# A change to a kernel

A Trainium2 kernel in Tile. Each change is traced through the code before it is run; then its result is given, and at the end why.

## The inputs

From the reference program:

~~~python
D_MODEL = 1024
BATCH = 1
SEQ = 1024
DEPTH = 2
N_MIXERS = 3
BLOCK = 128
ROPE_THETA = 500000.0
ROPE_FRAC = 4
EPS = 1e-6
NEG_INF = -1e30
A_HEADS = 8
A_QK_DIM = 128
A_ROPE_DIM = A_QK_DIM // ROPE_FRAC
A_NOPE_DIM = A_QK_DIM - A_ROPE_DIM
A_V_DIM = 128
A_KV_RANK = 256
IDX_HEADS = 16
IDX_DIM = 64
TOPK_MAX = 256
B_HEADS = 16
B_KV_HEADS = 4
B_HEAD_DIM = 64
B_WINDOW = 128
C_HEADS = 8
C_HEAD_DIM = 128
C_BRANCHES = ((128, 1), (512, 4), (2048, 16))
MEM_LEN = 256
MEM_HEADS = 4
MEM_HEAD_DIM = 64
MEM_WIDTH = MEM_HEADS * MEM_HEAD_DIM
D_FF = 2816
CONV_WIDTH = 3
MIX_WIDTH = 1024
OUT_IN = MIX_WIDTH + MEM_WIDTH
A_SPLITS = (A_HEADS * A_QK_DIM, A_KV_RANK, A_ROPE_DIM, IDX_HEADS * IDX_DIM, IDX_DIM, IDX_HEADS, MEM_WIDTH)
B_SPLITS = (B_HEADS * B_HEAD_DIM, B_KV_HEADS * B_HEAD_DIM, B_KV_HEADS * B_HEAD_DIM, MEM_WIDTH)
C_SPLITS = (C_HEADS * C_HEAD_DIM, C_HEADS * C_HEAD_DIM, C_HEADS * C_HEAD_DIM, MEM_WIDTH)
N_A = len(range(0, DEPTH, N_MIXERS))
def setup_inputs(seed: int = 0) -> dict:
    key = jax.random.key(seed)
    ks = iter(jax.random.split(key, 40))
    def w(shape, fan_in):
        return jax.random.normal(next(ks), shape, jnp.float32) * fan_in ** -0.5
    def gain(shape):
        return 1.0 + 0.02 * jax.random.normal(next(ks), shape, jnp.float32)
    x = jax.random.normal(next(ks), (BATCH, SEQ, D_MODEL), jnp.float32)
    mem = jax.random.normal(next(ks), (BATCH, MEM_LEN, D_MODEL), jnp.float32)
    offset = jax.random.randint(next(ks), (BATCH, 1), 0, 4096, dtype=jnp.int32)
    positions = offset + jnp.arange(SEQ, dtype=jnp.int32)[None, :]
    return {
        'x': x, 'mem': mem, 'positions': positions,
        'g_mix': gain((DEPTH, D_MODEL)), 'g_ffn': gain((DEPTH, D_MODEL)),
        'g_mem': gain((D_MODEL,)), 'g_final': gain((D_MODEL,)),
        'w_mem_kv': w((DEPTH, D_MODEL, 2 * MEM_WIDTH), D_MODEL),
        'a_w_in': w((N_A, D_MODEL, sum(A_SPLITS)), D_MODEL),
        'a_kv_norm': gain((N_A, A_KV_RANK)),
        'a_w_uk': w((N_A, A_KV_RANK, A_HEADS, A_NOPE_DIM), A_KV_RANK),
        'a_w_uv': w((N_A, A_KV_RANK, A_HEADS, A_V_DIM), A_KV_RANK),
        'a_w_out': w((N_A, OUT_IN, D_MODEL), OUT_IN),
        'b_w_in': w((N_B, D_MODEL, sum(B_SPLITS)), D_MODEL),
        'b_sinks': 0.5 * jax.random.normal(next(ks), (N_B, B_HEADS), jnp.float32),
        'b_w_out': w((N_B, OUT_IN, D_MODEL), OUT_IN),
        'c_w_in': w((N_C, D_MODEL, sum(C_SPLITS)), D_MODEL),
        'c_w_out': w((N_C, OUT_IN, D_MODEL), OUT_IN),
        'f_w_up': w((DEPTH, D_MODEL, 2 * D_FF), D_MODEL),
        'f_conv_w': w((DEPTH, CONV_WIDTH, D_FF), CONV_WIDTH),
        'f_conv_b': 0.02 * jax.random.normal(next(ks), (DEPTH, D_FF), jnp.float32),
        'f_w_down': w((DEPTH, D_FF, D_MODEL), D_FF),
    }
def setup_inputs(seed=0):
    import zlib
    import numpy as np
    out = dict(_drawn_inputs(seed))
    spreads = {}
    factors = {'g_mix': 3.67,
     'g_ffn': 2.711,
     'g_mem': 8.0,
     'g_final': 7.517,
     'a_kv_norm': 8.0,
     'b_sinks': 64.0,
     'f_conv_b': 3.889}
    for name, (base, spread) in spreads.items():
        noise = np.random.default_rng([zlib.crc32(name.encode()), seed]).standard_normal(out[name].shape)
        drawn = base * np.exp(spread * noise) if base else spread * noise
        out[name] = __import__('jax').numpy.asarray(drawn.astype(out[name].dtype))
    for name, factor in factors.items():
        out[name] = (out[name] * factor).astype(out[name].dtype)
    return out
~~~

## The kernel

This version passes the check below. Parts that the changes do not touch are left out, as marked.

~~~python
from collections import deque
import numpy as np
import concourse.bass as bass
from concourse import mybir
from concourse.masks import make_identity
F32 = mybir.dt.float32
R32 = mybir.dt.float32r
I32 = mybir.dt.int32
AF = mybir.ActivationFunctionType
OP = mybir.AluOpType
AX = mybir.AxisListType
D, T, HT, MEM = 1024, 1024, 512, 256
# ... lines 13 to 24 left out
class _Null:
# ... lines 26 to 29 left out
    def __getitem__(self, i):
        return self
# ... lines 32 to 35 left out
class Weights:
    LOAD, SPLIT = 5, 2
    def __init__(self, t, order):
        self.t, self.order, self.seen = t, order, []
        self.pos = self.loaded = self.ready = 0
        self.raw, self.hl = {}, {}
    def _load(self):
        i = self.loaded
        name, idx = self.order[i]
        src = self.t.a[name][idx]
# ... lines 46 to 50 left out
    def _split(self):
# ... lines 52 to 56 left out
        hi, lo = t.t4(1024, dt=R32), t.t4(1024, dt=R32)
        nc.scalar.copy(hi[:, :w], raw[:, :w])
        nc.gpsimd.tensor_tensor(lo[:, :w], raw[:, :w], hi[:, :w].bitcast(F32), op=OP.subtract)
        self.hl[i] = (hi, lo)
# ... lines 61 to 67 left out
    def get(self, name, idx):
        if self.order is None:
            self.seen.append((name, idx))
# ... lines 71 to 73 left out
        while self.ready <= i:
            self._split()
        self.pos += 1
        self.pump()
# ... lines 78 to 84 stand in the diff
    def __init__(self, nc, pools, a, order):
        self.nc, self.a = nc, a
# ... lines 87 to 92 stand in the diff
    def t2(self, *shape, dt=F32):
        return self.sb.tile([128, *shape], dt, name="t2", tag="t2", bufs=4)
    def st(self, n=8):
        return self.sb.tile([128, 8], F32, name="st", tag="st", bufs=24)[:, :n]
    def psS(self):
        return self.ps.tile([128, 1024], F32, name="pS", tag="S", bufs=2)
    def psB(self):
# ... lines 100 to 106 stand in the diff
                self._advance(b)
    def _advance(self, b):
        try:
            b[2] -= next(b[0])
        except StopIteration:
            self.bg.remove(b)
    def add_bg(self, gen, rate=1.0):
        b = [gen, rate, 0.0]
        self.bg.append(b)
        return b
    def finish_bg(self, *bs):
        for b in bs or list(self.bg):
            while b in self.bg:
                self._advance(b)
    def every(self, steps):
        for s in steps:
            self.tick(s())
# ... lines 124 to 128 left out
    def evac_hl(self, hi, lo, src, scale=1.0):
        nc = self.nc
        if scale == 1.0:
            nc.scalar.copy(hi, src)
            nc.vector.tensor_tensor(lo, src, hi.bitcast(F32), op=OP.subtract)
        else:
            nc.scalar.mul(hi, src, scale)
            nc.vector.scalar_tensor_tensor(lo, src, scale, hi.bitcast(F32), op0=OP.mult, op1=OP.subtract)
    def constants(self):
# ... lines 138 to 160 left out
        self.tri3 = c.tile([128, 128], F32, name="tri3")
# ... lines 162 to 170 left out
    def scratch(self):
        d = self.dr
        self.x_d = [d.tile([128, 8, HT], F32, name=f"x_d{h}") for h in range(2)]
        self.qi_d = d.tile([128, 16, T], F32, name="qi_d")
        self.q_d = d.tile([2, 128, 8, T], F32, name="q_d")
        self.ki_d = d.tile([2, 64, T], F32, name="ki_d")
        self.kr_d = d.tile([2, 32, T], F32, name="kr_d")
        self.qm_d = [d.tile([2, 128, 2, HT], F32, name=f"qm_d{i}") for i in range(4)]
        self.kT_d = [d.tile([128, 2, HT], F32, name=f"kT_d{h}") for h in range(8)]
        self.v_d = [d.tile([2, 128, 4, 256], F32, name=f"v_d{p}") for p in range(4)]
        self.mn_d = d.tile([2, 2, 128, 4, MEM], F32, name="mn_d")
        self.tab_d = d.tile([32, 2, T], F32, name="tab_d")
        self.qB_d = d.tile([128, 16, T], F32, name="qB_d")
        self.kB_d = d.tile([2, 256, T], F32, name="kB_d")
    def rope_tables(self):
# ... lines 186 to 196 left out
        for i in range(2):
# ... lines 198 to 200 left out
            src = ang
# ... lines 202 to 207 left out
        tab = self.t4(2, 256)
# ... lines 209 to 211 left out
    def load_table(self, kind, hf):
        tab = self.t4(2, HT)
        ts = slice(hf * HT, hf * HT + HT)
        for cs in range(2):
            def rows(lo, n, rep, at):
                src = self.tab_d[lo:lo + n, cs, ts]
                if rep > 1:
                    src = src.rearrange("n (o t) -> n o t", o=1).to_broadcast([n, rep, HT])
                self.dma(tab[at:at + n * rep, cs], src)
            if kind == "q32":
                rows(0, 16, 8, 0)
            elif kind == "q16":
                rows(16, 8, 16, 0)
            elif kind == "small":
                rows(0, 16, 1, 0)
                rows(16, 8, 1, 16)
                rows(16, 8, 1, 24)
            else:
                rows(16, 8, 4, 0)
        return tab
# ... lines 232 to 243 left out
        ps, nb = self.psB(), n // 128
# ... lines 245 to 254 left out
        for _ in range(3):
# ... lines 256 to 265 left out
    def norm_apply(self, rb, x, gain, per, out):
        nc = self.nc
        for i, xp in enumerate(x):
            h = self.t4(1024).rearrange("p (k n) -> p k n", k=per)
            hi = self.t4(1024, dt=R32).rearrange("p (k n) -> p k n", k=per)
            lo = self.t4(1024, dt=R32).rearrange("p (k n) -> p k n", k=per)
# ... lines 272 to 283 left out
    def norm(self, x, gain, out, wait=0):
        acc = None
        yield wait
        for xp in x:
            acc = self.norm_add(acc, xp.rearrange("p k n -> p (k n)"))
            yield 1200
        yield from self.norm_tail(acc, x, gain, out)
    def proj(self, out, unit, h, n0=0, n=HT):
# ... lines 292 to 298 left out
    def pair(self, name, j0, h, n0=0):
        S = self.psS().rearrange("p (j t) -> p j t", j=2)
        for e in range(2):
            self.proj(S[:, e, n0:], self.w.get(name, j0 + e), h, n0, HT - n0)
        return S[:, :, n0:]
    def rope_pair(self, S, tab, n0, scale):
        nc, n = self.nc, HT - n0
        tab = tab[:, :, n0:]
        t1, t2 = self.t4(2, HT)[:, :, n0:], self.t4(2, HT)[:, :, n0:]
        for e in range(2):
            nc.vector.tensor_tensor(t1[:, e], S[:, e], tab[:, 0], op=OP.mult)
        nc.vector.tensor_tensor(t2[:, 0], S[:, 1], tab[:, 1], op=OP.mult)
        nc.vector.tensor_tensor(t2[:, 1], S[:, 0], tab[:, 1], op=OP.mult)
        nc.vector.tensor_tensor(t1[:, 0], t1[:, 0], t2[:, 0], op=OP.subtract)
        nc.vector.tensor_tensor(t1[:, 1], t1[:, 1], t2[:, 1], op=OP.add)
        if scale != 1.0:
# ... lines 315 to 321 stand in the diff
            self.nc.gpsimd.tensor_tensor(lo, src, hi.bitcast(F32), op=OP.subtract)
# ... lines 323 to 330 stand in the diff
        nc.scalar.copy(sm, S)
        x2 = self.t2(HT)
        nc.scalar.copy(x2[0:32], S[32:64])
        t1, t2 = self.t4(2, HT), self.t4(2, HT)
        R = slice(0, rows)
        nc.vector.tensor_tensor(t1[R, 0], sm[R], tab[R, 0], op=OP.mult)
        nc.vector.tensor_tensor(t1[R, 1], x2[R], tab[R, 0], op=OP.mult)
        nc.gpsimd.tensor_tensor(t2[R, 0], x2[R], tab[R, 1], op=OP.mult)
# ... lines 339 to 344 left out
        self.evac_hl(zh[64:128], zl[64:128], sm[64:128])
        return sm, [(rh, zh), (rl, zl)]
    def store_qmem(self, S, slot):
        nc = self.nc
        ev, od = self.t4(2, HT, dt=R32), self.t4(2, HT, dt=R32)
        nc.scalar.mul(ev[0:64], S[0:64], 0.125)
        nc.scalar.mul(od[64:128], S[64:128], 0.125)
        nc.vector.scalar_tensor_tensor(ev[64:128], S[0:64], 0.125, ev[0:64].bitcast(F32),
# ... lines 353 to 360 stand in the diff
            m = self.t4(4, MEM)
            self.dma(m, self.a["mem"][:, 4 * i:4 * i + 4])
            mt.append(m)
# ... lines 364 to 370 left out
    def mem_kv(self, l):
        nc, mn = self.nc, self.mn
        def hl(k, cols=slice(None)):
            return mn[k // 4][0][:, k % 4, cols], mn[k // 4][1][:, k % 4, cols]
        khh, kll = self.t4(4, MEM, dt=R32), self.t4(4, MEM, dt=R32)
        for f in range(2):
            u = self.w.get("mem_kv", 4 * l + f)
            S = self.psB()
# ... lines 379 to 392 stand in the diff
        for b in range(2):
            S = self.psB()
            for k in range(8):
                cs = slice((k % 4) * 256, (k % 4) * 256 + 256)
                u = us[k // 4]
                self.mm3(S[:, :256], hl(k, slice(b * 128, b * 128 + 128)), (u[0][:, cs], u[1][:, cs]),
                         k == 0, k == 7)
            self.evac_hl(v[:, 0, b], v[:, 1, b], S[:, :256])
            yield 2600
        self.mkv = (khh, kll, v)
    def mem_units(self, slot):
        nc, box = self.nc, {}
        def first(qd, unit):
            if not box:
# ... lines 407 to 415 stand in the diff
                    q = box["q"][hd % 2][:, hd // 2, blk * 128:blk * 128 + 128]
                    nc.tensor.matmul(S[:, hd], q, khh[:, hd], start=True, stop=False)
# ... lines 418 to 426 stand in the diff
                                         accum_out=l[:, hd:hd + 1])
                nc.vector.reciprocal(r, l)
                for hd in range(4):
                    nc.gpsimd.tensor_scalar(Pt[:, hd], Pt[:, hd], r[:, hd:hd + 1], 1.0, op0=OP.mult, op1=OP.mult)
                unit.P.append(Pt)
                yield 0
        def second(qd, unit):
            v, pts = box["kv"][2], []
# ... lines 435 to 441 stand in the diff
                        for b in range(2):
                            nc.tensor.transpose(Tp[:, m * 256 + b * 128:m * 256 + b * 128 + 128],
                                                unit.P[b][:, hd, m * 128:m * 128 + 128], self.ident)
# ... lines 445 to 452 stand in the diff
                        self.mm3(Dp[:, :256], (v[:, 0, m, cs], v[:, 1, m, cs]),
                                 (pts[h0][:, 0, m], pts[h0][:, 1, m]), m == 0, m == 1)
                    rows = slice((h0 % 2) * 64, (h0 % 2) * 64 + 64)
# ... lines 456 to 462 stand in the diff
        def step(d):
            if not box:
                box.append([self.w.get(name, 2 * c + i) for i in range(2)])
            us, o = box[0], get_o()
            Dp = self.psB()
            ds = slice(d * 128, d * 128 + 128)
            for f in range(2):
                self.mm3(Dp, (us[f][0][:, ds], us[f][1][:, ds]), (o[0][:, f], o[1][:, f]), f == 0, f == 1)
            xd = x[d // 2][:, d % 2]
            nc.vector.tensor_tensor(xd, xd, Dp, op=OP.add)
            if final:
                final(d)
            return 1300
        return [lambda d=d: step(d) for d in range(8)]
    def ffn(self, l, halves, done=None):
# ... lines 478 to 523 left out
        def down(c):
            us = [self.w.get(f"down{l}", 2 * c + i) for i in range(2)]
            for hf, x, h, hook in halves:
                gh, gl = G.pop((hf, c))
                for dp in range(4):
                    S = self.psS().rearrange("p (k t) -> p k t", k=2)
# ... lines 530 to 546 left out
    def win_a(self, hf, h):
        nc = self.nc
# ... lines 549 to 565 stand in the diff
            for b in range(4):
                nc.tensor.transpose(Tp[:, b * 128:b * 128 + 128], sm[:, b * 128:b * 128 + 128], self.ident)
            nc.scalar.mul(self.wtok[:, 4 * hf:4 * hf + 4], Tp.rearrange("p (b f) -> p b f", b=4)[:, :, 64:80],
                          1.0 / 32)
# ... lines 570 to 581 stand in the diff
        nc.scalar.copy(cf, S)
        def latent_norm():
# ... lines 584 to 586 left out
            rb = yield from self.norm_scale(acc, 2, HT, 256)
            out = []
# ... lines 589 to 602 stand in the diff
            self.ki = [self.t4(T, dt=R32) for _ in range(2)]
# ... lines 604 to 618 stand in the diff
                for i in range(2):
                    for p, (s0, s1) in zip(Sp, pieces):
                        nc.tensor.matmul(p[:, :s1 - s0], q[:, e], self.ki[i][:, s0:s1], start=i == 0, stop=i == 1)
                tmp = self.t4(1024)
                for p, (s0, s1) in zip(Sp, pieces):
                    nc.scalar.activation(tmp[:, s0:s1], p[:, :s1 - s0], AF.Relu)
                wv = self.wtok[:, blk, hd:hd + 1]
                if hd == 0:
                    nc.vector.tensor_scalar(work[:, :n], tmp[:, :n], wv, 1.0, op0=OP.mult, op1=OP.mult)
# ... lines 628 to 635 stand in the diff
            for b in blks:
# ... lines 637 to 651 stand in the diff
        for i in range(n):
            queue.extend(arrivals.get(i, ()))
            upto = min([k for k in arrivals if k > i] + [n])
            quota = -(-len(queue) // (upto - i))
            gens = []
# ... lines 657 to 662 stand in the diff
                    ns = next(g, None)
                    if ns is None:
                        gens.remove(g)
                    else:
                        self.tick(ns)
                if quota > 0:
                    quota -= 1
                    self.tick(queue.popleft()())
            for _ in range(quota):
                self.tick(queue.popleft()())
        while queue:
            self.tick(queue.popleft()())
    def attn_a(self, hf, x, mem, final):
        nc = self.nc
        kT, V, oT, Q = {}, {}, {}, {}
        ts = slice(hf * HT, hf * HT + HT)
        cn = self.cn[hf]
        def kv_steps(p):
            box = []
            def kstep(e):
                if not box:
                    u = self.w.get("ukv", p)
                    box.append(u)
# ... lines 686 to 707 stand in the diff
                Dp = self.psB().rearrange("p (b v) -> p b v", b=2)
                for b in range(2):
                    bs = slice((2 * b2 + b) * 128, (2 * b2 + b) * 128 + 128)
                    for c in range(2):
                        us = slice(c * 448 + 192, c * 448 + 448)
                        self.mm3(Dp[:, b], (cn[0][:, c, bs], cn[1][:, c, bs]), (u[0][:, us], u[1][:, us]),
                                 c == 0, c == 1)
                vv = V[p][hf]
# ... lines 716 to 722 stand in the diff
            unit.P, sts = [], []
            for bb in range(2):
                blk = 4 * hf + 2 * qd + bb
                n = (blk + 1) * 128
                S = self.psS()
                q = [Q[hd][:, i, (2 * qd + bb) * 128:(2 * qd + bb) * 128 + 128] for i in range(2)]
                pieces = [(0, min(n, 512))] + ([(512, n)] if n > 512 else [])
                for i, (qi, ki) in enumerate(((0, 0), (0, 1), (1, 0))):
                    for c, (s0, s1) in enumerate(pieces):
                        nc.tensor.matmul(S[:, s0:s1], q[qi], kT[hd][c][:, ki, :s1 - s0], start=i == 0, stop=i == 2)
                mask = self.work[blk][:, :n] if blk > 1 else self.m01[:, 128 * (1 - blk):]
                Pt = self.t4(1024)
                st = self.st(3)
                nc.vector.tensor_tensor_reduce(Pt[:, :n], S[:, :n], mask, -A_SCALE, 3e38, op0=OP.add, op1=OP.min,
# ... lines 737 to 743 stand in the diff
                nc.vector.reciprocal(st[:, 2:3], st[:, 1:2])
                nc.gpsimd.tensor_scalar(Pt[:, :n], Pt[:, :n], st[:, 2:3], 1.0, op0=OP.mult, op1=OP.mult)
                yield 0
        def second(p, hd, qd, unit):
            if p not in oT:
                oT[p] = (self.t4(2, HT, dt=R32), self.t4(2, HT, dt=R32))
            i1 = 4 * hf + 2 * qd + 1
# ... lines 751 to 757 stand in the diff
                    at = 0
                    for j in (2 * c, 2 * c + 1):
                        for b in range(2):
                            if j == i1 and b == 0:
                                continue
                            nc.tensor.transpose(Tp[:, at:at + 128], unit.P[b][:, j * 128:j * 128 + 128], self.ident)
# ... lines 764 to 782 stand in the diff
        self.every(kv_steps(0))
        units = list(mem[0])
        m = len(units)
        units += [Unit(first, second, p, 2 * p + e, qd) for p in range(4) for e in range(2) for qd in range(2)]
        lag = 2
        arrivals = {m + lag: self.wout_steps("a_out", 4, mem[1], x, None)}
# ... lines 789 to 795 left out
    def win_b(self, hf, h):
        nc = self.nc
        ts = slice(hf * HT, hf * HT + HT)
        tab = self.load_table("q16", hf)
        tabk = self.load_table("k16", hf)
        S = self.pair("b_in", 0, h)
        sm, parts = self.rotated_rows(S[:, 0], tabk, 32)
        kh, kl = self.t2(HT, dt=R32), self.t2(HT, dt=R32)
# ... lines 804 to 820 stand in the diff
        for b2 in range(2):
            Dp = self.psB().rearrange("p (b v) -> p b v", b=2)
            for b in range(2):
                bs = slice((2 * b2 + b) * 128, (2 * b2 + b) * 128 + 128)
                for k in range(8):
                    cs = slice((k % 4) * 256, (k % 4) * 256 + 256)
# ... lines 827 to 829 left out
                self.tick(2600)
            self.evac_hl(vh[:, 2 * b2:2 * b2 + 2], vl[:, 2 * b2:2 * b2 + 2], Dp)
        def qd(hl, j):
            return self.qB_d[hl * 64 + j * 8:hl * 64 + j * 8 + 8].rearrange("i h t -> (i h) t")[:, ts]
# ... lines 834 to 849 stand in the diff
            blk = 4 * hf + i
            lo = 128 if blk == 0 else 0
            S = self.psS().rearrange("p (h m) -> p h m", h=4)
            k0 = (blk - 1) * 128 + lo
            for e in range(4):
                q = Q[g][e // 2][:, e % 2, i * 128:i * 128 + 128]
                for hl in range(2):
                    nc.tensor.matmul(S[:, e, lo:], q, self.kB[hl][g][:, k0:k0 + 256 - lo], start=hl == 0, stop=hl == 1)
            Pt = unit.P = self.t4(4, 256)
            nm, l, r, es = self.st(4), self.st(4), self.st(4), self.st(4)
# ... lines 860 to 874 left out
        def second(g, i, unit):
            blk = 4 * hf + i
# ... lines 877 to 879 left out
            pts = {}
            for m in parts:
# ... lines 882 to 884 left out
                pt = pts[m] = self.t4(2, HT, dt=R32)
                self.evac_hl(pt[:, 0], pt[:, 1], Tp)
            yield 880
            Op = self.psB()
            for m in parts:
                kb = blk - 1 + m
                vv = self.vB[kb // 4]
                vs = (slice(None), kb % 4, slice(g * 64, g * 64 + 64))
# ... lines 893 to 912 stand in the diff
            t = self.t4(2, HT)
            self.dma(t, src[:, 2 * i:2 * i + 2])
            x.append(t)
        return x
    def store_x(self, x, dst):
        for i in range(4):
            self.dma(dst[:, 2 * i:2 * i + 2], x[i])
    def final_sq(self, x):
        box = [None]
        def hook(d):
            if d % 2:
                box[0] = self.norm_add(box[0], x[d // 2].rearrange("p k n -> p (k n)"))
        return box, hook
    def run(self):
        nc, a = self.nc, self.a
        self.cn, self.work, self.vB = {}, {}, {}
# ... lines 929 to 932 left out
        mem = self.mem_norm()
        next(mem)
        x0 = self.load_x(a["x"][0])
# ... lines 936 to 939 left out
        for _ in rope:
            pass
        for _ in mem:
            pass
        h0, h1 = [], []
        b0 = self.add_bg(self.norm(x0, g[:, 0], h0))
        for ns in self.mem_kv(0):
            self.tick(ns)
        for i, t in enumerate(self.mn):
            for e in range(2):
                self.dma(self.mn_d[i, e], t[e].bitcast(F32))
# ... lines 951 to 971 stand in the diff
            last = self.attn_a(hf, x, mem, hook)
            h = []
            if hf == 0:
                mem = self.mem_units(1)
                units = mem[0]
                fill = [lambda u=u: u.first() for u in units] + [lambda u=u: u.second() for u in units]
# ... lines 978 to 992 left out
            mem = ([], mem[1])
            if hf == 1:
                del self.mn
                hB0, x0 = [], self.load_x(self.x_d[0])
                bn = self.add_bg(self.norm(x0, g[:, 1], hB0, 20000))
            acc, hook = self.final_sq(x)
            self.ffn(0, [(hf, x, h, hook)])
            if hf == 0:
                self.finish_bg(late)
                self.store_x(x, self.x_d[0])
        self.finish_bg(bn)
        del h
        x1, hB1 = x, []
        b1 = self.add_bg(self.norm_tail(acc[0], x1, g[:, 1], hB1))
        self.win_b(0, hB0)
# ... lines 1008 to 1022 stand in the diff
        self.finish_bg(b0)
        b1 = self.add_bg(self.norm_tail(acc1[0], x1, g[:, 4], h1))
        f0, hook0 = self.final_sq(x0)
        f1, hook1 = self.final_sq(x1)
        fin = {0: (x0, f0), 1: (x1, f1)}
        self.ffn(1, [(0, x0, h0, hook0), (1, x1, LazyList(h1, lambda: self.finish_bg(b1)), hook1)],
                 lambda hf: self.add_bg(self.final_norm(hf, fin[hf][0], fin[hf][1][0])))
        self.finish_bg()
    def final_norm(self, hf, x, acc):
# ... lines 1032 to 1034 left out
        for i in range(4):
# ... lines 1036 to 1039 left out
            self.dma(self.a["out"][hf][:, 2 * i:2 * i + 2], o)
            yield 1200
    @staticmethod
# ... lines 1043 to 1048 stand in the diff
    def __getitem__(self, i):
        self.complete()
        return self.items[i]
# ... lines 1052 to 1056 left out
            tc.tile_pool(name="ps", bufs=1, space=bass.MemoryType.PSUM) as ps, \
# ... lines 1058 to 1069 left out
def _pack(i):
    q0, c0, kr0, qi0, ki0, w0, qm0 = 0, 1024, 1280, 1312, 2336, 2400, 2416
    small = [kr0 + i_ for i_ in range(16)] + [ki0 + i_ for i_ in range(8)] + [-1] * 8
# ... lines 1073 to 1129 left out
~~~

## The check

Each version is built for the chip and then run in the instruction-level simulator with its race detector on. The run must end, and the outputs must be finite and agree with the reference within bounds. A version can fail by a data race, a semaphore race, a deadlock, NaN or inf, wrong values, a read of memory that it has not written, or a refusal by the build. The simulator fills memory that was never written with NaN and refuses most reads of bytes that still belong to an earlier tile. Tile gives a tile its slot at its first write; tiles of one tag take their slots in the order in which the code first writes them, while other ready work may be reordered; a deadlock over slots is found when the kernel is built.

## Change 1, to the kernel above

~~~diff
--- before.py
+++ after.py
@@ -78,7 +78,7 @@
         return self.hl.pop(i)
 class Unit:
     def __init__(self, first, second, *args):
-        self.P = None
+        self.P = self.before = None
         self.first = lambda: first(*args, self)
         self.second = lambda: second(*args, self)
 class Trunk:
@@ -87,6 +87,8 @@
         self.sb, self.cst, self.ps, self.dr = pools
         self.w = Weights(self, order)
         self.bg = []
+        self.clock = 0.0
+        self.pending = deque()
     def t4(self, *shape, dt=F32):
         return self.sb.tile([128, *shape], dt, name="t4", tag="t4", bufs=self.N_T4)
     N_T4 = 47
@@ -100,7 +102,22 @@
         return self.ps.tile([128, 512], F32, name="pB", tag="B", bufs=4)
     def dma(self, out, in_):
         self.nc.sync.dma_start(out, in_)
+    def store(self, key, dst, src):
+        self.pending.append((self.clock + self.DEFER, key, dst, src))
+    DEFER = 4000
+    def flush(self, key):
+        n = max((i + 1 for i, p in enumerate(self.pending) if p[1] == key), default=0)
+        for _ in range(n):
+            _, _, dst, src = self.pending.popleft()
+            self.dma(dst, src)
+    def load(self, key, dst, src):
+        self.flush(key)
+        self.dma(dst, src)
     def tick(self, ns):
+        self.clock += ns
+        while self.pending and self.pending[0][0] <= self.clock:
+            _, _, dst, src = self.pending.popleft()
+            self.dma(dst, src)
         for b in list(self.bg):
             b[2] += ns * b[1]
             while b[2] > 0 and b in self.bg:
@@ -315,7 +332,7 @@
             nc.scalar.mul(t2, t1, scale)
             return t2
         return t1
-    def store_hl(self, src, dst, scale=1.0, in_sbuf=False):
+    def store_hl(self, key, src, dst, scale=1.0, in_sbuf=False):
         hi, lo = self.t4(2, HT, dt=R32)[:, :, :src.shape[-1]], self.t4(2, HT, dt=R32)[:, :, :src.shape[-1]]
         if in_sbuf:
             self.nc.scalar.copy(hi, src)
@@ -323,8 +340,8 @@
         else:
             self.evac_hl(hi, lo, src, scale)
         for e in range(2):
-            self.dma(dst(0, e), hi[:, e].bitcast(F32))
-            self.dma(dst(1, e), lo[:, e].bitcast(F32))
+            self.store(key, dst(0, e), hi[:, e].bitcast(F32))
+            self.store(key, dst(1, e), lo[:, e].bitcast(F32))
     def rotated_rows(self, S, tab, rows):
         nc = self.nc
         sm = self.t2(HT)
@@ -353,8 +370,8 @@
                                        op0=OP.mult, op1=OP.subtract)
         nc.vector.scalar_tensor_tensor(od[0:64], S[64:128], 0.125, od[64:128].bitcast(F32),
                                        op0=OP.mult, op1=OP.subtract)
-        self.dma(self.qm_d[slot][0], ev.bitcast(F32))
-        self.dma(self.qm_d[slot][1], od.bitcast(F32))
+        self.store(("qm", slot), self.qm_d[slot][0], ev.bitcast(F32))
+        self.store(("qm", slot), self.qm_d[slot][1], od.bitcast(F32))
     def mem_norm(self):
         mt = []
         for i in range(2):
@@ -379,14 +396,14 @@
             for k in range(8):
                 ks = slice(k * 128, k * 128 + 128)
                 self.mm3(S[:, :MEM], (u[0][:, ks], u[1][:, ks]), hl(k), k == 0, k == 7)
+            own = [slice(0, 64), slice(64, 128)]
             for e in range(2):
-                own = slice(64 * e, 64 * e + 64)
-                oth = slice(64 - 64 * e, 128 - 64 * e)
-                hd = 2 * f + e
-                nc.scalar.copy(khh[own, hd], S[own, :MEM])
-                nc.scalar.copy(khh[oth, hd], S[own, :MEM])
-                nc.vector.tensor_tensor(kll[own, hd], S[own, :MEM], khh[own, hd].bitcast(F32), op=OP.subtract)
-                nc.vector.tensor_tensor(kll[oth, hd], S[own, :MEM], khh[own, hd].bitcast(F32), op=OP.subtract)
+                for rows in own:
+                    nc.scalar.copy(khh[rows, 2 * f + e], S[own[e], :MEM])
+            for e in range(2):
+                for rows in own:
+                    nc.vector.tensor_tensor(kll[rows, 2 * f + e], S[own[e], :MEM],
+                                            khh[own[e], 2 * f + e].bitcast(F32), op=OP.subtract)
             yield 2600
         us = [self.w.get("mem_kv", 4 * l + 2 + i) for i in range(2)]
         v = self.t4(2, 2, MEM, dt=R32)
@@ -407,9 +424,9 @@
                 box["kv"] = self.mkv
                 box["q"] = [self.t4(2, HT, dt=R32) for _ in range(2)]
                 for e in range(2):
-                    self.dma(box["q"][e].bitcast(F32), self.qm_d[slot][e])
+                    self.load(("qm", slot), box["q"][e].bitcast(F32), self.qm_d[slot][e])
             khh, kll, v = box["kv"]
-            unit.P, sts = [], []
+            unit.P = []
             for blk in (2 * qd, 2 * qd + 1):
                 S = self.psS().rearrange("p (h m) -> p h m", h=4)
                 for hd in range(4):
@@ -418,9 +435,7 @@
                     nc.tensor.matmul(S[:, hd], q, kll[:, hd], start=False, stop=True)
                 nm, l, r = self.st(4), self.st(4), self.st(4)
                 nc.vector.tensor_reduce(nm, S, axis=AX.X, op=OP.max, negate=True)
-                sts.append((S, nm, l, r))
                 yield 900
-            for S, nm, l, r in sts:
                 Pt = self.t4(4, MEM)
                 for hd in range(4):
                     nc.scalar.activation(Pt[:, hd], S[:, hd], AF.Exp, bias=nm[:, hd:hd + 1],
@@ -435,7 +450,7 @@
             if "o" not in box:
                 box["o"] = (self.t4(2, HT, dt=R32), self.t4(2, HT, dt=R32))
             oh, ol = box["o"]
-            for hd in range(5):
+            for hd in range(6):
                 if hd < 4:
                     Tp = self.psB()
                     for m in range(2):
@@ -445,8 +460,8 @@
                     pt = self.t4(2, 2, 256, dt=R32)
                     self.evac_hl(pt[:, 0], pt[:, 1], Tp.rearrange("p (m q) -> p m q", m=2))
                     pts.append(pt)
-                if hd > 0:
-                    h0 = hd - 1
+                if hd > 1:
+                    h0 = hd - 2
                     Dp = self.psB()
                     cs = slice((h0 // 2) * 128, (h0 // 2) * 128 + 128)
                     for m in range(2):
@@ -456,7 +471,7 @@
                     os_ = (rows, h0 // 2, slice(qd * 256, qd * 256 + 256))
                     self.evac_hl(oh[os_], ol[os_], Dp[rows, :256])
                 if hd:
-                    yield 1540 if hd == 1 else 1100
+                    yield 1100
         return [Unit(first, second, qd) for qd in range(2)], lambda: box["o"]
     def wout_steps(self, name, c, get_o, x, final):
         nc, box = self.nc, []
@@ -549,17 +564,17 @@
         n0 = 256 if hf == 0 else 0
         ts = slice(hf * HT, hf * HT + HT)
         tq = slice(hf * HT + n0, hf * HT + HT)
+        tab, tabq = self.load_table("small", hf), self.load_table("q16", hf)
         S = self.psS()
         self.proj(S[:, :HT], self.w.get("a_in", 0), h)
-        tab = self.load_table("small", hf)
         sm, parts = self.rotated_rows(S[:, :HT], tab, 32)
         for hl, (r, z) in enumerate(parts):
             r, z = r.bitcast(F32), z.bitcast(F32)
-            self.dma(self.kr_d[hl, 0:16, ts], r[0:16, 0])
-            self.dma(self.kr_d[hl, 16:32, ts], r[0:16, 1])
-            self.dma(self.ki_d[hl, 0:8, ts], r[16:24, 0])
-            self.dma(self.ki_d[hl, 8:16, ts], r[16:24, 1])
-            self.dma(self.ki_d[hl, 16:64, ts], z[80:128])
+            self.store("kr", self.kr_d[hl, 0:16, ts], r[0:16, 0])
+            self.store("kr", self.kr_d[hl, 16:32, ts], r[0:16, 1])
+            self.store("ki", self.ki_d[hl, 0:8, ts], r[16:24, 0])
+            self.store("ki", self.ki_d[hl, 8:16, ts], r[16:24, 1])
+            self.store("ki", self.ki_d[hl, 16:64, ts], z[80:128])
         def weights_of_heads():
             yield 6000
             Tp = self.psB()
@@ -570,12 +585,16 @@
         wt = self.add_bg(weights_of_heads())
         def qi(hl, j):
             return self.qi_d[hl * 64 + j * 8:hl * 64 + j * 8 + 8].rearrange("i h t -> (i h) t")[:, tq]
-        tab = self.load_table("q16", hf)
+        if hf == 0:
+            self.store_qmem(self.pair("a_in", 19, h), hf)
+            yield
         for j in range(0, 8, 2):
             S = self.pair("a_in", 1 + j, h, n0)
-            src = self.rope_pair(S, tab, n0, 1.0) if j == 0 else S
-            self.store_hl(src, lambda hl, e: qi(hl, j + e), in_sbuf=j == 0)
-        self.load_kidx(hf)
+            src = self.rope_pair(S, tabq, n0, 1.0) if j == 0 else S
+            self.store_hl("qi", src, lambda hl, e: qi(hl, j + e), in_sbuf=j == 0)
+            if j == 0:
+                self.load_kidx(hf)
+        tab = self.load_table("q32", hf)
         yield
         S = self.pair("a_in", 9, h)
         cf = self.t4(2, HT)
@@ -589,14 +608,13 @@
             yield from self.norm_apply(rb, [cf], self.kvg, 2, out)
             self.cn[hf] = out[0]
         cb = self.add_bg(latent_norm())
-        tab = self.load_table("q32", hf)
         for j in (6, 0, 2, 4):
             S = self.pair("a_in", 11 + j, h)
             src = self.rope_pair(S, tab, 0, 1.0) if j == 6 else S
-            self.store_hl(src, lambda hl, e: self.q_d[hl, (j + e) * 16:(j + e) * 16 + 16]
+            self.store_hl("q", src, lambda hl, e: self.q_d[hl, (j + e) * 16:(j + e) * 16 + 16]
                           .rearrange("i h t -> (i h) t")[:, ts], in_sbuf=j == 6)
-        S = self.pair("a_in", 19, h)
-        self.store_qmem(S, hf)
+        if hf == 1:
+            self.store_qmem(self.pair("a_in", 19, h), hf)
         self.finish_bg(wt, cb)
     def load_kidx(self, hf):
         if hf == 0:
@@ -604,15 +622,23 @@
         ts = slice(hf * HT, hf * HT + HT)
         for hl in range(2):
             for dup in range(2):
-                self.dma(self.ki[hl][64 * dup:64 * dup + 64, ts].bitcast(F32), self.ki_d[hl, :, ts])
-    def indexer(self, blk):
-        nc, n = self.nc, (blk + 1) * 128
-        pieces = [(0, min(n, 512))] + ([(512, n)] if n > 512 else [])
-        work = self.t4(1024)
-        self.work[blk] = work
-        for g in range(2):
-            q = self.t4(8, 128, dt=R32)
-            self.dma(q.bitcast(F32), self.qi_d[:, 8 * g:8 * g + 8, blk * 128:blk * 128 + 128])
+                self.load("ki", self.ki[hl][64 * dup:64 * dup + 64, ts].bitcast(F32), self.ki_d[hl, :, ts])
+    def load_qidx(self, blk, g):
+        q = self.t4(8, 128, dt=R32)
+        self.load("qi", q.bitcast(F32), self.qi_d[:, 8 * g:8 * g + 8, blk * 128:blk * 128 + 128])
+        return q
+    def indexer(self, blks):
+        nc = self.nc
+        todo = [(b, g) for b in blks for g in range(2)]
+        q = self.load_qidx(*todo[0])
+        yield 3000
+        for k, (blk, g) in enumerate(todo):
+            nxt = self.load_qidx(*todo[k + 1]) if k + 1 < len(todo) else None
+            n = (blk + 1) * 128
+            pieces = [(0, min(n, 512))] + ([(512, n)] if n > 512 else [])
+            if g == 0:
+                self.work[blk] = self.t4(1024)
+            work = self.work[blk]
             for e in range(8):
                 hd = 8 * g + e
                 Sp = [self.psB() for _ in pieces]
@@ -628,8 +654,10 @@
                 else:
                     nc.vector.scalar_tensor_tensor(work[:, :n], tmp[:, :n], wv, work[:, :n], op0=OP.mult, op1=OP.add)
                 yield 2 * 0.42 * n
-        dg = work[:, blk * 128:n]
-        nc.vector.tensor_tensor(dg, dg, self.tri3, op=OP.add)
+            if g:
+                dg = work[:, blk * 128:n]
+                nc.vector.tensor_tensor(dg, dg, self.tri3, op=OP.add)
+            q = nxt
     def topk(self, blks):
         nc = self.nc
         for _ in range(TOPK // 8):
@@ -637,15 +665,13 @@
                 wk = self.work[b][:, :(b + 1) * 128]
                 m8 = self.sb.tile([128, 8], F32, name="m8", tag="m8", bufs=4)
                 nc.vector.max(m8, wk)
+                yield 1.05 * (b + 1) * 128 + 70
                 nc.vector.match_replace(wk, m8, wk, -3.4e38)
-                yield 2 * (1.05 * (b + 1) * 128 + 70)
+                yield 1.05 * (b + 1) * 128 + 70
         for b in blks:
             wk = self.work[b][:, :(b + 1) * 128]
             nc.vector.tensor_scalar(wk, wk, -3.2e38, NEG, op0=OP.is_gt, op1=OP.mult)
             yield 600
-    def index_bg(self, blks):
-        for b in blks:
-            yield from self.indexer(b)
     def pipeline(self, units, lag, arrivals):
         n = len(units) + lag
         queue = deque()
@@ -657,6 +683,8 @@
             if i >= lag:
                 gens.append(units[i - lag].second())
             if i < len(units):
+                if units[i].before:
+                    units[i].before()
                 gens.append(units[i].first())
             while gens:
                 for g in list(gens):
@@ -686,22 +714,22 @@
                     V[p] = [(self.t4(4, 256, dt=R32), self.t4(4, 256, dt=R32)) for _ in range(hf + 1)]
                     if hf:
                         for i in range(2):
-                            self.dma(V[p][0][i].bitcast(F32), self.v_d[p][i])
+                            self.load("v", V[p][0][i].bitcast(F32), self.v_d[p][i])
                 u, hd = box[0], 2 * p + e
                 kT[hd] = [self.t4(2, HT, dt=R32) for _ in range(hf + 1)]
                 q = Q[hd] = self.t4(2, HT, dt=R32)
-                self.dma(q.bitcast(F32), self.q_d[:, :, hd, ts].rearrange("l p t -> p l t"))
+                self.load("q", q.bitcast(F32), self.q_d[:, :, hd, ts].rearrange("l p t -> p l t"))
                 if hf:
-                    self.dma(kT[hd][0].bitcast(F32), self.kT_d[hd])
+                    self.load("kT", kT[hd][0].bitcast(F32), self.kT_d[hd])
                 kt = kT[hd][hf]
-                self.dma(kt[96:128].bitcast(F32), self.kr_d[:, :, ts].rearrange("l p t -> p l t"))
+                self.load("kr", kt[96:128].bitcast(F32), self.kr_d[:, :, ts].rearrange("l p t -> p l t"))
                 Dp = self.psB()
                 for c in range(2):
                     us = slice(c * 448 + e * 96, c * 448 + e * 96 + 96)
                     self.mm3(Dp[0:96], (u[0][:, us], u[1][:, us]), (cn[0][:, c], cn[1][:, c]), c == 0, c == 1)
                 self.evac_hl(kt[0:96, 0], kt[0:96, 1], Dp[0:96])
                 if not hf:
-                    self.dma(self.kT_d[hd], kt.bitcast(F32))
+                    self.store("kT", self.kT_d[hd], kt.bitcast(F32))
                 return 1300
             def vstep(b2):
                 u = box[0]
@@ -716,7 +744,7 @@
                 self.evac_hl(vv[0][:, 2 * b2:2 * b2 + 2], vv[1][:, 2 * b2:2 * b2 + 2], Dp)
                 if not hf and b2 == 1:
                     for i in range(2):
-                        self.dma(self.v_d[p][i], vv[i].bitcast(F32))
+                        self.store("v", self.v_d[p][i], vv[i].bitcast(F32))
                 return 1300
             return [lambda: kstep(0), lambda: vstep(0), lambda: vstep(1), lambda: kstep(1)]
         def first(p, hd, qd, unit):
@@ -737,7 +765,8 @@
                                                accum_out=st[:, 0:1])
                 unit.P.append(Pt)
                 sts.append((st, n))
-                yield 1.3 * n
+                self.tick(1.3 * n)
+            yield 0
             for Pt, (st, n) in zip(unit.P, sts):
                 nc.scalar.activation(Pt[:, :n], Pt[:, :n], AF.Exp, bias=st[:, 0:1], scale=-1.0,
                                      accum_out=st[:, 1:2])
@@ -751,7 +780,7 @@
             nch = (i1 + 1) // 2
             pts = {}
             Op = None
-            for c in range(nch + 1):
+            for c in range(nch + 2):
                 if c < nch:
                     Tp = self.psB()
                     w = 384 if c == nch - 1 else 512
@@ -764,19 +793,21 @@
                             at += 128
                     pt = pts[c] = self.t4(2, HT, dt=R32)
                     self.evac_hl(pt[:, 0, :w], pt[:, 1, :w], Tp[:, :w])
-                if c > 0:
+                if c == 0:
+                    continue
+                if c > 1:
                     if Op is None:
                         Op = self.psB()
-                    pt = pts.pop(c - 1)
+                    pt = pts.pop(c - 2)
                     for e in range(2):
-                        j = 2 * (c - 1) + e
+                        j = 2 * (c - 2) + e
                         vv = V[p][j // 4]
                         vs = (slice(None), j % 4, slice((hd % 2) * 128, (hd % 2) * 128 + 128))
                         o = Op[:, 128:256] if j == i1 else Op[:, :256]
                         ps = slice(256 * e, 256 * e + (128 if j == i1 else 256))
                         self.mm3(o, (vv[0][vs], vv[1][vs]), (pt[:, 0, ps], pt[:, 1, ps]), j == 0, j == i1)
-                if 0 < c < nch:
-                    yield 1500 if c == 1 else 1080
+                if c < nch + 1:
+                    yield 870 if c == 1 else 1080
             os_ = (slice(None), hd % 2, slice(qd * 256, qd * 256 + 256))
             self.evac_hl(oT[p][0][os_], oT[p][1][os_], Op[:, :256])
             yield 650
@@ -804,17 +835,17 @@
         self.evac_hl(kh, kl, S[:, 1])
         for hl, (r, z) in enumerate(parts):
             r, z = r.bitcast(F32), z.bitcast(F32)
-            self.dma(self.kB_d[hl, 0:32, ts], r[0:32, 0])
-            self.dma(self.kB_d[hl, 32:64, ts], r[0:32, 1])
-            self.dma(self.kB_d[hl, 64:128, ts], z[64:128])
-            self.dma(self.kB_d[hl, 128:256, ts], (kh, kl)[hl].bitcast(F32))
+            self.store("kB", self.kB_d[hl, 0:32, ts], r[0:32, 0])
+            self.store("kB", self.kB_d[hl, 32:64, ts], r[0:32, 1])
+            self.store("kB", self.kB_d[hl, 64:128, ts], z[64:128])
+            self.store("kB", self.kB_d[hl, 128:256, ts], (kh, kl)[hl].bitcast(F32))
         if hf == 0:
             self.kB = [[self.t4(T, dt=R32) for _ in range(4)] for _ in range(2)]
         for hl in range(2):
             kd = self.kB_d[hl].rearrange("(d g) t -> d g t", g=4)
             for g in range(4):
                 for dup in range(2):
-                    self.dma(self.kB[hl][g][64 * dup:64 * dup + 64, ts].bitcast(F32), kd[:, g, ts])
+                    self.load("kB", self.kB[hl][g][64 * dup:64 * dup + 64, ts].bitcast(F32), kd[:, g, ts])
         us = [self.w.get("b_in", 2 + i) for i in range(2)]
         vh, vl = self.t4(4, 256, dt=R32), self.t4(4, 256, dt=R32)
         self.vB[hf] = (vh, vl)
@@ -834,16 +865,16 @@
         for j in range(0, 8, 2):
             S = self.pair("b_in", 4 + j, h)
             src = self.rope_pair(S, tab, 0, 0.125) if j == 0 else S
-            self.store_hl(src, lambda hl, e: qd(hl, j + e), 0.125, in_sbuf=j == 0)
+            self.store_hl("qB", src, lambda hl, e: qd(hl, j + e), 0.125, in_sbuf=j == 0)
         S = self.pair("b_in", 12, h)
         self.store_qmem(S, 2 + hf)
-    def attn_b(self, hf, x, mem, final):
+    def attn_b(self, hf, x, final):
         nc = self.nc
         Q, oT = {}, {}
         def load_q(g):
             q = Q[g] = [self.t4(2, HT, dt=R32) for _ in range(2)]
             for e in range(2):
-                self.dma(q[e].bitcast(F32), self.qB_d[:, 4 * g + 2 * e:4 * g + 2 * e + 2, hf * HT:hf * HT + HT])
+                self.load("qB", q[e].bitcast(F32), self.qB_d[:, 4 * g + 2 * e:4 * g + 2 * e + 2, hf * HT:hf * HT + HT])
         def first(g, i, unit):
             if i == 0 and g < 3:
                 load_q(g + 1)
@@ -893,20 +924,15 @@
                 self.mm3(Op[0:64], (vv[0][vs], vv[1][vs]), (pts[m][:, 0], pts[m][:, 1]), m == parts[0], m == 1)
             oh, ol = oT[g]
             O4 = Op[0:64].rearrange("p (f e q) -> p f e q", f=2, e=2)
+            os_ = [(slice(64 * e, 64 * e + 64), slice(None), slice(i * 128, i * 128 + 128)) for e in range(2)]
             for e in range(2):
-                os_ = (slice(64 * e, 64 * e + 64), slice(None), slice(i * 128, i * 128 + 128))
-                self.evac_hl(oh[os_], ol[os_], O4[:, :, e])
+                nc.scalar.copy(oh[os_[e]], O4[:, :, e])
+            for e in range(2):
+                nc.vector.tensor_tensor(ol[os_[e]], O4[:, :, e], oh[os_[e]].bitcast(F32), op=OP.subtract)
             yield 1300
-        load_q(0)
-        units = list(mem[0])
-        m = len(units)
-        units += [Unit(first, second, g, i) for g in range(4) for i in range(4)]
-        lag = 2
-        arrivals = {m + lag: self.wout_steps("b_out", 4, mem[1], x, None)}
-        for g in range(3):
-            arrivals[m + 4 * g + 4 + lag] = self.wout_steps("b_out", g, lambda g=g: oT[g], x, None)
-        self.pipeline(units, lag, arrivals)
-        return self.wout_steps("b_out", 3, lambda: oT[3], x, final)
+        units = [Unit(first, second, g, i) for g in range(4) for i in range(4)]
+        outs = [self.wout_steps("b_out", g, lambda g=g: oT[g], x, final if g == 3 else None) for g in range(4)]
+        return units, outs, load_q
     def load_x(self, src):
         x = []
         for i in range(4):
@@ -951,21 +977,26 @@
         del self.mn
         self.finish_bg(b0)
         del x0
-        b1 = self.add_bg(self.norm(self.load_x(a["x"][1]), g[:, 0], h1, 6000))
-        for _ in self.win_a(0, h0):
+        x1 = self.load_x(a["x"][1])
+        mem = self.mem_units(0)
+        w = self.win_a(0, h0)
+        next(w)
+        bm = self.add_bg(self.chain([f for u in mem[0] for f in (u.first, u.second)]), 0.5)
+        b1 = self.add_bg(self.norm(x1, g[:, 0], h1, 15000))
+        for _ in w:
             pass
-        self.finish_bg(b1)
-        del h0
+        self.finish_bg(b1, bm)
+        del h0, x1
         def early():
-            yield from self.index_bg((2, 3))
+            yield from self.indexer((2, 3))
             yield from self.topk((2, 3))
         e = [self.add_bg(early(), 0.9)]
         for _ in self.win_a(1, h1):
-            e.append(self.add_bg(self.index_bg((4, 5, 6, 7)), 0.7))
+            e.append(self.add_bg(self.indexer((4, 5, 6, 7)), 0.7))
         self.finish_bg(*e)
         del h1
         late = self.add_bg(self.topk((4, 5, 6, 7)), 0.55)
-        mem = self.mem_units(0)
+        mem = ([], mem[1])
         for hf in range(2):
             x = self.load_x(a["x"][hf])
             acc, hook = self.final_sq(x)
@@ -1008,15 +1039,29 @@
         self.finish_bg(b1)
         self.store_x(x1, self.x_d[1])
         del hB0, x1, x
+        mem = self.mem_units(2)
+        bm = self.add_bg(self.chain([f for u in mem[0] for f in (u.first, u.second)]), 0.5)
         self.win_b(1, hB1)
+        self.finish_bg(bm)
         del hB1
         nc.vector.tensor_scalar(self.nsink, self.sink, -1.0, 1.0, op0=OP.mult, op1=OP.mult)
-        acc0, hook = self.final_sq(x0)
-        last = self.attn_b(0, x0, self.mem_units(2), hook)
-        x1 = self.load_x(self.x_d[1])
-        self.every(last)
-        acc1, hook = self.final_sq(x1)
-        last = self.attn_b(1, x1, self.mem_units(3), hook)
+        acc0, hook0 = self.final_sq(x0)
+        u0, outs0, lq0 = self.attn_b(0, x0, hook0)
+        lq0(0)
+        x1 = LazyX(lambda: self.load_x(self.x_d[1]))
+        acc1, hook1 = self.final_sq(x1)
+        u1, outs1, lq1 = self.attn_b(1, x1, hook1)
+        mem1 = self.mem_units(3)
+        mem1[0][0].before = lambda: lq1(0)
+        lag = 2
+        arrivals = {2: self.wout_steps("b_out", 4, mem[1], x0, None),
+                    16 + 4: self.wout_steps("b_out", 4, mem1[1], x1, None)}
+        for c in range(4):
+            arrivals[4 * c + 4 + lag + (c == 3)] = outs0[c]
+            if c < 3:
+                arrivals[18 + 4 * c + 4 + lag + (c == 2)] = outs1[c]
+        self.pipeline(u0 + mem1[0] + u1, lag, arrivals)
+        last = outs1[3]
         h0, h1 = [], []
         b0 = self.add_bg(self.norm_tail(acc0[0], x0, g[:, 4], h0, 0))
         self.every(last)
@@ -1043,6 +1088,15 @@
     def chain(fns):
         for f in fns:
             yield from f()
+class LazyX:
+    def __init__(self, load):
+        self.load, self.x = load, None
+    def __getitem__(self, i):
+        if self.x is None:
+            self.x = self.load()
+        return self.x[i]
+    def __iter__(self):
+        return iter([self[i] for i in range(4)])
 class LazyList:
     def __init__(self, items, complete):
         self.items, self.complete = items, complete
~~~

### Trace

1. Diff, in order.
- `Unit`: adds `before`.
- `Trunk`: adds `clock` and `pending`; `store`/`flush`/`load` defer DRAM stores by 4000 ns of `tick` time.
- `store_hl`, `store_qmem`, `win_a`, `kv_steps`, `win_b`: stores go through keys "qi", "q", ("qm", slot), "kr", "ki", "kT", "v", "kB", "qB".
- `mem_kv`: copies and subtractions regrouped.
- `mem_units`: one S tile at a time; value products lag two heads.
- `win_a`: `a_in` 19 moved first for hf 0 with an extra `yield`; tables and `load_kidx` moved.
- `indexer`: takes a list and prefetches q. `topk`: splits its yields.
- `pipeline`: calls `before`. `attn_a`: `tick` inside `first`, chunk lag two.
- `attn_b`: returns units; `run` joins both halves in one pipeline, runs memory units in the background and adds `LazyX`.

2. Can a DRAM load be issued before its deferred store? `flush` takes `n` as one past the last pending entry with the key and pops that many from the left, so every match goes out first. The printed readers are `load_qidx` ("qi"), `load_kidx` ("ki"), `kstep` ("q", "kT", "kr"), `kv_steps` ("v"), `win_b` ("kB"), `load_q` ("qB") and memory `first` (("qm", slot)). Each names the key of its store. `x_d`, `mn_d` and `tab_d` keep direct DMAs. The Trainium skill says two DMAs through one engine are unordered without a semaphore; once store precedes load in the code, Tile adds that wait from the DRAM tile's history. Closed.

3. Does a deferred store read a source that has changed or lost its slot? `hi`, `lo`, `ev`, `od`, `r`, `z`, `kt` and `vv` are not rewritten in printed lines after their stores are queued. `vv` is queued at `b2 == 1`, after both halves are evacuated. `pending` holds views, and the tile's release depends on all accessors, so the late store keeps the slot. The store itself needs no later t4 allocation. The destination lambda is evaluated inside `store_hl` at once, so the loop's `j` is right.

4. `win_a` generator trips. For hf 0: store slot 0, `yield`, the qi loop, `yield`, the rest. `run` does `next(w)`, adds `bm`, then drains `w`; ("qm", 0) is already queued when `first` loads. For hf 1 the first yield is inside `if hf == 0`, so there is one yield and the indexer for blocks 4 to 7 is added once. All four qi pairs and `load_kidx(1)` precede it. Blocks 2 and 3 need q columns 256..511 and `ki` 0..511, both stored by hf 0.

5. `indexer` prefetch: `todo` for (2, 3) is (2,0),(2,1),(3,0),(3,1). Trip 0 uses the first q, loads (2,1), and allocates `work[2]`; `hd == 0` writes it before any read. Trip 1 has g=1, reuses `work[2]`, and adds `tri3` over 256:384. The last trip has `nxt = None`. `topk` starts afterwards. Splitting its yield leaves `m8` live between `max` and `match_replace`; two generators at most, four buffers.

6. Memory `second`, hd 0..5: pts appended at 0..3; at hd=2 head 0 is consumed, at hd=5 head 3. All four heads are covered and `rows` comes from `h0`. In `attn_a.second` with nch=1: c=0 transposes and continues, c=1 yields, c=2 consumes `pts.pop(0)`. With nch=4 the chunks 0..3 are consumed at c=2..5. j runs 0..i1, so start and stop are intact.

7. PSUM S has two slots. Can a background S held across `yield 900` block the main code? The main projection holds one S through `pair` and evacuates it before the next pair; the background now holds one. In code order at most two are alive, so a third write only needs a release written earlier. The old two-S list would not have fitted here; its removal is what makes this hold. Tag B: `Tp` and `Dp` are evacuated before each yield in memory `second`, and indexer pieces are consumed in the step. `attn_a` holds only `Op` across yields. No bank cycle.

8. `attn_a.first` calls `self.tick` within a generator. It is run by `pipeline`, not from `bg`, so no generator is re-entered. `yield 0` is not None, so it is not removed early.

9. Joined `attn_b` pipeline: units 0..15, memory 16..17, second half 18..33, n=36. Unit 3 finishes its `second` at i=5, and `outs0[0]` arrives at 6. Unit 15 finishes at 17, `outs0[3]` at 19 with quota covering all 8 steps before 20. Memory seconds run at 18 and 19; their output arrives at 20. `outs1[0]` arrives at 24, after unit 21 at 23; `outs1[2]` at 33, after unit 29 at 31. Keys 2, 6, 10, 14, 19, 20, 24, 28, 33 are distinct. `before` at i=16 loads `Q[0]` of the second half, before unit 18. `hook0` fills `acc0` in `outs0[3]`, before `norm_tail`; `hook1` fills `acc1` through `last`.

10. `LazyX` supplies `__getitem__` and `__iter__`; `x[d // 2][:, d % 2]` and `enumerate(x)` work. The store to `x_d[1]` precedes the lazy load.

11. t4 slots: 47. The tightest new place is `win_b(1)` with `bm`. Live: `x0` 4, `hB1` 8, `kB` 8, `vB` 4, `mkv` 3, giving 27. Weights, read from LOAD 5 and SPLIT 2: about 3 raw, 4 split and 4 held in `us`, giving 11. Memory: q 2, P 2, o 2, pts 2 and briefly 3. With one table this reaches 47 or 48 if all coincide. They need not: at rate 0.5, with a pair near 10.4 µs, hd=3 (three pts) falls near background time 4.0 µs, before the V phase at about 5.2; unit 1's third pt falls near 10.2 µs, at the last V tick, after `us` is spent. The exact pump is in left-out lines, so this stays a tight count without a shown cycle.

12. New operands: `mem_kv` and `attn_b` keep the same operand pairs, one PSUM and one SBUF input per VectorE instruction, which the Trainium skill permits; it warns of two PSUM inputs. The copies of `khh` precede the subtractions reading `khh[own[e]]`.

13. Weighing: keys, arrivals and lags all close. The riskiest new access is the deferred store's read-back, closed by `self.flush(key)` in `load`. The remaining risk is a slot deadlock in t4 while memory units overlap `win_b(1)`; the printed lines do not show it. The forecast is a pass.

Verdict before the run: it passes the check (chance of passing: 75 in 100).

### Result

The version passed the check.

## Why change 1 passed

A near version deadlocked:

~~~text
DeadlockException: Deadlock detected!
Tile pS_658 (needed by I-659, InstMatmult from kernel.py::434) is waiting for a slot of tag 'S' of pool 'ps' (bufs=2); all of that tag's slots are held by pS_614, pS_633.
If the tiles on a line above must be live at the same time, raise bufs= for their tag or give some of them another tag.
  line 1181, in kernel: with _tile.TileContext(nc) as tc:
~~~

From that version to this one:

~~~diff
--- before.py
+++ after.py
@@ -427,5 +427,5 @@
                     self.load(("qm", slot), box["q"][e].bitcast(F32), self.qm_d[slot][e])
             khh, kll, v = box["kv"]
-            unit.P, sts = [], []
+            unit.P = []
             for blk in (2 * qd, 2 * qd + 1):
                 S = self.psS().rearrange("p (h m) -> p h m", h=4)
@@ -436,7 +436,5 @@
                 nm, l, r = self.st(4), self.st(4), self.st(4)
                 nc.vector.tensor_reduce(nm, S, axis=AX.X, op=OP.max, negate=True)
-                sts.append((S, nm, l, r))
                 yield 900
-            for S, nm, l, r in sts:
                 Pt = self.t4(4, MEM)
                 for hd in range(4):
~~~

`bm` now runs the memory units in the background, while `win_a` and `win_b` also write S tiles through `pair`. Tag S has `bufs=2`. The easiest place to break was memory `first`: each block takes `self.psS()`, and `yield 900` hands control back before the Exp reads that tile.

In this version the Exp activations follow `yield 900` inside the same `for blk` loop. The first block's S is therefore read for the last time before the second block's S is first written. The background holds one S, and a `pair` in progress holds the other.

The near version kept S in `sts` and ran Exp only in `for S, nm, l, r in sts:`, after both blocks. Its message has `pS_658`, needed by an `InstMatmult`, waiting while `pS_614` and `pS_633` hold both slots. The hunk that begins at line 427 puts `kernel.py::434` at the `khh` matmul of memory `first`, so `pS_658` is a memory block's S. Likely it is the second block's, `pS_633` is the first block's and `pS_614` a half-built projection pair. The first block's Exp comes later in the code, and it first writes `l`, a tile of tag "st", after the second block's `nm`, so it cannot run ahead of that block.

The deciding rule is in the code (`bufs=2`) and the message: a slot must be released by work that does not sit behind the waiting write. Before the change the `sts` list stood too; in `attn_b` it ran inside `pipeline`, where printed units take S one `first` at a time and `wout_steps` uses B.

On a chip. No chip run of this version is shown, and a pass in the simulator leaves that open.

The trace in hindsight. Step 7 decided the S question: it counted one background S plus one projection S against two slots, and said "The old two-S list would not have fitted here", which the near run confirms.

Step 11 rested on left-out lines and a guess: the pump, the raw weight tiles and the ticks behind "a pair near 10.4 µs" are not printed. It also passed over hd=2, where three pts are already live at 1800 + 1100 = 2900 ns of background time. The pass settles that t4 does not deadlock in this build. Step 13 ranked the deferred read-back as riskiest; it closes as step 2 says, but the near run shows the S order was at least as fragile.

To carry over. When a generator that holds PSUM tiles across a yield is moved into the background of code using the same tag, count its held tiles plus the foreground's half-built one against `bufs`, and where these already fill `bufs`, check that a held tile's last read precedes the generator's next first write of that tag.
